# A change to a kernel

A Trainium2 kernel in Tile for eight cores. Each change is traced through the code before it is run; then its result is given, and at the end why.

## The inputs

From the reference program:

~~~python
D_MODEL = 1024
BATCH = 1
SEQ = 1024
DEPTH = 1
HEAD_DIM = 64
N_Q_HEADS = D_MODEL // HEAD_DIM
N_KV_HEADS = 2
GQA_GROUP = N_Q_HEADS // N_KV_HEADS
WINDOW = 128
ATTN_WIDTH = N_Q_HEADS * HEAD_DIM
KV_WIDTH = N_KV_HEADS * HEAD_DIM
N_BUCKETS = 32
MAX_DISTANCE = 128
SGU_WIDTH = D_MODEL
SGU_GROUPS = 8
SGU_GROUP_DIM = SGU_WIDTH // SGU_GROUPS
CHUNK = 128
N_BRANCHES = 2
EPS = 1e-6
NEG_INF = -1e30
SPLITS = (ATTN_WIDTH, KV_WIDTH, KV_WIDTH, ATTN_WIDTH, SGU_WIDTH, SGU_WIDTH, SGU_WIDTH, D_MODEL, D_MODEL)
IN_COLS = 2 * ATTN_WIDTH + 2 * KV_WIDTH + 3 * SGU_WIDTH + N_BRANCHES * D_MODEL
kernel_name = "hybrid_swa_sink_gmlp_gated_block"
_drawn_inputs = setup_float32
def setup_float32(seed: int = 0) -> dict:
    key = jax.random.key(0)
    ks = jax.random.split(key, 16)
    f32 = jnp.float32
    nrm = lambda k, shape, s: jax.random.normal(k, shape, f32) * s
    return {
        "x": nrm(ks[0], (BATCH, SEQ, D_MODEL), 1.0),
        "rel_bias": nrm(ks[1], (N_BUCKETS, N_Q_HEADS), 0.5),
        "pre_norm": 1.0 + nrm(ks[2], (DEPTH, D_MODEL), 0.05),
        "post_norm": 1.0 + nrm(ks[3], (DEPTH, D_MODEL), 0.05),
        "w_in": nrm(ks[4], (DEPTH, D_MODEL, IN_COLS), D_MODEL ** -0.5),
        "sinks": nrm(ks[5], (DEPTH, N_Q_HEADS), 0.5),
        "sgu_ln_g": 1.0 + nrm(ks[6], (DEPTH, SGU_WIDTH), 0.05),
        "sgu_ln_b": nrm(ks[7], (DEPTH, SGU_WIDTH), 0.02),
        "w_spatial": nrm(ks[8], (DEPTH, SGU_GROUPS, CHUNK, CHUNK), CHUNK ** -0.5),
        "b_spatial": 1.0 + nrm(ks[9], (DEPTH, SGU_GROUPS, CHUNK), 0.1),
        "w_branch_a": nrm(ks[10], (DEPTH, ATTN_WIDTH, D_MODEL), ATTN_WIDTH ** -0.5),
        "w_branch_b": nrm(ks[11], (DEPTH, SGU_WIDTH, D_MODEL), SGU_WIDTH ** -0.5),
        "w_out": nrm(ks[12], (DEPTH, D_MODEL, D_MODEL), D_MODEL ** -0.5),
    }
def setup_float32(seed=0):
    import zlib
    import numpy as np
    out = dict(_drawn_inputs(seed))
    spreads = {}
    factors = {'sinks': 8.0, 'sgu_ln_g': 2.929, 'sgu_ln_b': 7.314}
    for name, (base, spread) in spreads.items():
        noise = np.random.default_rng([zlib.crc32(name.encode()), seed]).standard_normal(out[name].shape)
        drawn = base * np.exp(spread * noise) if base else spread * noise
        out[name] = __import__('jax').numpy.asarray(drawn.astype(out[name].dtype))
    for name, factor in factors.items():
        out[name] = (out[name] * factor).astype(out[name].dtype)
    return out
def setup_inputs():
    return {k: jnp.asarray(v).astype(jnp.bfloat16) for k, v in setup_float32(0).items()}
~~~

## The kernel

This version passes the check below.

~~~python
import numpy as np
import ml_dtypes
import concourse.bass as bass
from concourse import mybir
from concourse.libnrt import (
    PhysicalAddress,
    get_dma_mask_from_physical,
    logical_to_physical_core_id,
)
BF = mybir.dt.bfloat16
F32 = mybir.dt.float32
ACT = mybir.ActivationFunctionType
ALU = mybir.AluOpType
EPS = 1e-6
NEG = -1e30
WINDOW = 128
N_BUCKETS = 32
MAX_DISTANCE = 128
ROWS = ("core_a", "core_b")
OFF_Q, OFF_K, OFF_V, OFF_GA, OFF_U, OFF_VB, OFF_GB, OFF_MA, OFF_MB = (
    0, 1024, 1152, 1280, 2304, 3328, 4352, 5376, 6400)
def input_shard_spec():
    return {
        "x": (None, ROWS, None),
        "rel_bias": (None, "hbm"),
        "sinks": (None, "hbm"),
        "post_norm": (None, "hbm"),
        "sgu_ln_g": (None, "hbm"),
        "sgu_ln_b": (None, "hbm"),
        "w_spatial": (None, "hbm", None, None),
        "b_spatial": (None, "hbm", None),
        "w_branch_a": (None, None, "hbm"),
        "w_branch_b": (None, None, "hbm"),
        "w_out": (None, None, "hbm"),
    }
def _peer(arm, rank):
    base = arm.logical - arm.logical % 8
    phys = logical_to_physical_core_id(base + rank, arm.node_id_4)
    pa = PhysicalAddress.from_phys(phys, arm.node_id_4)
    return pa, get_dma_mask_from_physical(arm.pa.phys, phys)
def _mask_between(arm, src, dst):
    base = arm.logical - arm.logical % 8
    s = logical_to_physical_core_id(base + src, arm.node_id_4)
    d = logical_to_physical_core_id(base + dst, arm.node_id_4)
    return get_dma_mask_from_physical(s, d)
def _bucket(dist):
    max_exact = N_BUCKETS // 2
    large = max_exact + (np.log(np.maximum(dist, max_exact) / max_exact)
                         / np.log(MAX_DISTANCE / max_exact)
                         * (N_BUCKETS - max_exact)).astype(np.int32)
    large = np.minimum(large, N_BUCKETS - 1)
    return np.where(dist < max_exact, dist, large).astype(np.int32)
def _constants():
    bf = ml_dtypes.bfloat16
    t = np.arange(384)
    dist = 255 - t
    ok = (dist >= 0) & (dist < WINDOW)
    buck = _bucket(np.clip(dist, 0, None))
    onehot = np.zeros((33, 384), np.float32)
    onehot[buck[ok], t[ok]] = 1.0
    onehot[32, ~ok] = 1.0
    flags = np.zeros((8, 128), np.float32)
    flags[0:2] = NEG
    return onehot.astype(bf), flags
def kernel(tc, ins, outs):
    nc = tc.nc
    POOL, SP = mybir.EngineType.Pool, mybir.EngineType.SP
    PE, V, S, G = nc.tensor, nc.vector, nc.scalar, nc.gpsimd
    x, w_in, out = ins["x"], ins["w_in"], outs[0]
    onehot_np, flags_np = _constants()
    onehot_d = nc.inline_tensor(onehot_np, name="c_onehot")
    flags_d = nc.inline_tensor(flags_np, name="c_flags")
    scr = nc.dram_tensor("bias_scr", [8, 384], BF)
    pace_d = nc.dram_tensor("pace_scr", [16, 8], BF)
    pace_f = nc.dram_tensor("pace_scr_f", [16, 8], F32)
    tags = {"w_vb": "wA", "w_o": "wA", "w_q": "wB", "w_ba": "wB", "w_u": "wC", "w_mb": "wC"}
    with (
        tc.sbuf_pool(name="sb", bufs=1) as sb,
        tc.sbuf_pool(name="wk", bufs=2) as wk,
        tc.psum_pool(name="ps", bufs=8) as pp,
        tc.manual_schedule(),
    ):
        x_sb = sb.tile([128, 2, 1024], BF, name="x_sb")
        ident = sb.tile([128, 128], BF, name="ident")
        gTr = sb.tile([8, 128], BF, name="gTr")
        rel = sb.tile([33, 8], BF, name="rel")
        onehot = sb.tile([33, 384], BF, name="onehot")
        warm = sb.tile([128, 256], BF, name="warm")
        V.memset(warm[:], 0.0)
        V.memset(rel[32:33, :], NEG)
        nc.sync.dma_start(out=x_sb[:, 0, :], in_=x[0, 0:128, :])
        nc.scalar.dma_start(out=gTr[:], in_=ins["pre_norm"][0, :].rearrange("(k p) -> k p", p=128))
        nc.scalar.dma_start(out=x_sb[:, 1, :], in_=x[0, 128:256, :])
        flip = sb.tile([128, 128], BF, name="flip")
        causal = sb.tile([128, 128], BF, name="causal")
        ones = sb.tile([128, 128], BF, name="ones")
        G.memset(ones[:], 1.0)
        G.affine_select(out=ident[:], in_=ones[:], pattern=[[1, 128]], base=0, channel_multiplier=-1,
                        compare_op=ALU.is_equal, fill=0.0)
        nc.gpsimd.dma_start(out=rel[0:32, :], in_=ins["rel_bias"][:, :])
        nc.gpsimd.dma_start(out=onehot[:], in_=onehot_d[:, :])
        G.affine_select(out=flip[:], in_=ones[:], pattern=[[1, 128]], base=-127, channel_multiplier=1,
                        compare_op=ALU.is_equal, fill=0.0)
        G.affine_select(out=causal[:], in_=ones[:], pattern=[[1, 128]], base=0, channel_multiplier=-1,
                        compare_op=ALU.is_ge, fill=0.0)
        pid = nc.sync.partition_id()
        half = nc.sync.snap(pid % 2)
        c512 = nc.sync.snap(half * 512)
        r512 = nc.sync.snap(512 - half * 512)
        w_src = w_in[0].rearrange("(k p) c -> p k c", p=128)
        def w_tile(name, width=512):
            return sb.tile([128, 8, width], BF, name=name, tag=tags.get(name, name))
        def load_k(t, off, chunks):
            n = 8 // chunks
            for i in range(chunks):
                nc.sync.dma_start(out=t[:, i * n:(i + 1) * n, :],
                                  in_=w_src[:, i * n:(i + 1) * n, bass.ds(half * 512 + off, 512)])
        def load_c(t, off, width=512, chunks=2, parts=None):
            n = width // chunks
            for i in parts or range(chunks):
                nc.sync.dma_start(out=t[:, :, i * n:(i + 1) * n],
                                  in_=w_src[:, :, bass.ds(half * width + off + i * n, n)])
        def load_rows(t, src):
            for j, off in ((0, c512), (1, r512)):
                nc.sync.dma_start(out=t[:, 4 * j:4 * j + 4, :],
                                  in_=src[0, bass.ds(off, 512), :].rearrange("(k p) c -> p k c", p=128))
        def load(name, shape, src, dtype=BF):
            t = sb.tile(shape, dtype, name=name)
            nc.sync.dma_start(out=t[:], in_=src)
            return t
        w_vb = w_tile("w_vb")
        load_k(w_vb, OFF_VB, 4)
        paces = []
        def pace(src):
            i = len(paces)
            paces.append(src)
            nc.sync.dma_start(out=(pace_f if src.dtype == F32 else pace_d)[i:i + 1, 0:src.shape[-1]], in_=src)
        w_ga, w_ma, w_bb = (w_tile(n) for n in ("w_ga", "w_ma", "w_bb"))
        brev = sb.tile([128, 8, 256], BF, name="brev")
        postg = sb.tile([128, 512], BF, name="postg")
        xr = sb.tile([128, 512], BF, name="xr")
        postgT = sb.tile([128, 4], BF, name="postgT")
        xr2 = sb.tile([128, 2, 256], BF, name="xr2")
        st_own = sb.tile([128, 2, 6], F32, name="st_own")
        st_rem = sb.tile([128, 2, 6], F32, name="st_rem")
        kv_own = sb.tile([128, 2, 192], BF, name="kv_own")
        kv_halo = sb.tile([128, 192], BF, name="kv_halo")
        V.memset(kv_halo[:], 0.0)
        gb_own = sb.tile([128, 4, 256], BF, name="gb_own")
        gb_rem = sb.tile([128, 4, 256], BF, name="gb_rem")
        ga_own = sb.tile([128, 4, 256], BF, name="ga_own")
        ga_rem = sb.tile([128, 4, 256], BF, name="ga_rem")
        blocks = ((0, 128), (128, 64), (192, 64))
        m_own = [sb.tile([128, 4, n], BF, name=f"m_own{i}") for i, (_, n) in enumerate(blocks)]
        m_rem = [sb.tile([128, 4, n], BF, name=f"m_rem{i}") for i, (_, n) in enumerate(blocks)]
        ss_own = [sb.tile([128, 1], F32, name=f"ss_own{i}") for i in range(3)]
        ss_rem = [sb.tile([128, 1], F32, name=f"ss_rem{i}") for i in range(3)]
        fin = [sb.tile([128, 256], BF, name=f"fin{i}") for i in range(2)]
        allr = [[sb.tile([128, 2, 1024] if i == 0 else [128, 1024], BF, name=f"allr{i}{h}") for h in range(2)]
                for i in range(3)]
        shared = [st_rem, kv_halo, gb_rem, ga_rem, *m_rem, *ss_rem, *allr[0], *allr[1], *allr[2]]
        neghalf = sb.tile([128, 2], F32, name="neghalf")
        G.memset(neghalf[:], -0.5)
        ones1 = sb.tile([1, 128], BF, name="ones1")
        V.memset(ones1[:], 1.0)
        scrap = sb.tile([128, 1], F32, name="scrap")
        def rsqrt_pool(dst, src, scale):
            G.tensor_scalar(dst, src, scale, EPS, ALU.mult, ALU.add)
            G.tensor_tensor(dst, dst, neghalf[:, 0:dst.shape[1]], ALU.pow)
        with tc.collective(replica_groups=[list(range(8))], shared_outs=[t[:] for t in shared], sems=16) as cc:
            s_st, s_kv, s_gb, s_ga = cc.sems[0:4]
            s_m, s_s, s_o = cc.sems[4:7], cc.sems[7:10], cc.sems[10:16]
            def to_partner(dst, src, sem):
                for arm in tc.SwitchCoreId([POOL]):
                    pa, mask = _peer(arm, (arm.logical % 8) ^ 1)
                    cc.remote_dma(dst, src, remote_sem=sem, pid=pa.pnc, routing_id=pa.rid, dma_engine_mask=mask)
                cc.wait_inc(sem, 16, acquire=[dst])
            S.activation(scrap[:], ones[:, 0:1], ACT.Gelu)
            wps = pp.tile([128, 512], F32, name="wps", tag="ps")
            for i in range(11):
                PE.matmul(wps[:, 0:256], lhsT=warm[:, 0:128], rhs=warm[:], start=True, stop=True)
            xT = sb.tile([128, 8, 256], BF, name="xT")
            ssq = sb.tile([128, 2], F32, name="ssq")
            rs = sb.tile([128, 2], F32, name="rs")
            diag = sb.tile([128, 2, 128], BF, name="diag")
            gT = sb.tile([128, 8], BF, name="gT")
            ext = sb.tile([8, 384], BF, name="ext")
            def bias_rows():
                eps_ = pp.tile([8, 384], F32, name="eps_", tag="ps")
                PE.matmul(eps_[:], lhsT=rel[:], rhs=onehot[:], start=True, stop=True)
                S.copy(ext[:], eps_[:])
            xps = {}
            for b in range(2):
                sq = wk.tile([128, 1024], BF, name="sq")
                S.activation(sq[:], x_sb[:, b, :], ACT.Square, accum_out=ssq[:, b:b + 1])
                for k4 in range(2):
                    ps = xps[k4, b] = pp.tile([128, 4, 128], BF, name="xps", tag="ps")
                    for k in range(4):
                        kk = 4 * k4 + k
                        PE.transpose(ps[:, k, :], x_sb[:, b, kk * 128:(kk + 1) * 128], ident[:])
                        if b == 0 and kk == 1:
                            gps = pp.tile([128, 8], BF, name="gps", tag="ps")
                            PE.transpose(gps[:], gTr[:], ident[0:8, 0:8])
                            V.tensor_copy(gT[:], gps[:])
            for k4 in range(2):
                for b in range(2):
                    V.tensor_tensor(xT[:, 4 * k4:4 * k4 + 4, b * 128:(b + 1) * 128], xps[k4, b][:],
                                    gT[:, 4 * k4:4 * k4 + 4].unsqueeze(2).to_broadcast([128, 4, 128]), ALU.mult)
            bias_rows()
            w_u = w_tile("w_u")
            w_k = w_tile("w_k", 64)
            w_v = w_tile("w_v", 64)
            w_q = w_tile("w_q")
            w_gb = w_tile("w_gb")
            for k in (0, 4):
                nc.sync.dma_start(out=w_u[:, k:k + 4, 0:256],
                                  in_=w_src[:, k:k + 4, bass.ds(half * 512 + OFF_U, 256)])
            load_c(w_k, OFF_K, 64, 1)
            load_c(w_v, OFF_V, 64, 1)
            rsqrt_pool(rs[:], ssq[:], 1.0 / 1024)
            for b in range(2):
                V.tensor_scalar(diag[:, b, :], ident[:], rs[:, b:b + 1], None, ALU.mult)
            rB = sb.tile([128, 256], BF, name="rB")
            hT = sb.tile([128, 8, 256], BF, name="hT")
            vps = [pp.tile([128, 512], F32, name="vps", tag="ps") for _ in range(2)]
            for k in range(0, 8, 2):
                for b in range(2):
                    for kk in (k, k + 1):
                        PE.matmul(vps[b][:], lhsT=xT[:, kk, b * 128:(b + 1) * 128], rhs=w_vb[:, kk, :],
                                  start=kk == 0, stop=kk == 7)
                    if k == 4 and b == 0:
                        rps = pp.tile([128, 256], F32, name="rps", tag="ps")
                        PE.matmul(rps[:], lhsT=ones[:], rhs=diag[:].rearrange("p b f -> p (b f)"),
                                  start=True, stop=True)
                        S.copy(rB[:], rps[:])
                        for k2 in range(0, 8, 2):
                            V.tensor_tensor(hT[:, k2:k2 + 2, :], xT[:, k2:k2 + 2, :],
                                            rB[:].unsqueeze(1).to_broadcast([128, 2, 256]), ALU.mult)
            nc.sync.dma_start(out=scr[:, :], in_=ext[:])
            load_c(w_q, OFF_Q, parts=(0,))
            for k in (0, 4):
                nc.sync.dma_start(out=w_u[:, k:k + 4, 256:512],
                                  in_=w_src[:, k:k + 4, bass.ds(half * 512 + OFF_U + 256, 256)])
            nc.sync.dma_start(out=brev[:], in_=bass.AP(scr, 0, [[1, 128], [384, 8], [1, 256]]))
            sinks = load("sinks", [128, 8], ins["sinks"][0, :].partition_broadcast(128))
            flag = load("flag", [128, 1], flags_d[bass.ds(pid, 1), :].rearrange("a p -> p a"), F32)
            vg = sb.tile([128, 2, 512], BF, name="vg")
            for b in range(2):
                S.activation(vg[:, b, :], vps[b][:], ACT.Gelu, scale=rs[:, b:b + 1])
                V.bn_stats(st_own[:, b, :], vg[:, b, :])
            def proj_pair(w, i):
                ps = pp.tile([128, 2, 256], F32, name="prj", tag="ps")
                for j in range(2):
                    c = 2 * i + j
                    for k in range(8):
                        PE.matmul(ps[:, j, :], lhsT=w[:, k, c * 128:(c + 1) * 128], rhs=hT[:, k, :],
                                  start=k == 0, stop=k == 7)
                return ps
            w_kd = sb.tile([128, 8, 2, 64], BF, name="w_kd")
            for j in range(2):
                G.tensor_copy(w_kd[:, :, j, :], w_k[:])
            to_partner(st_rem[:], st_own[:], s_st)
            lng = load("lng", [128, 512], ins["sgu_ln_g"][0, :].partition_broadcast(128))
            lnb = load("lnb", [128, 512], ins["sgu_ln_b"][0, :].partition_broadcast(128))
            uT = sb.tile([128, 4, 256], BF, name="uT")
            def proj_u(i):
                ps = proj_pair(w_u, i)
                S.activation(uT[:, 2 * i:2 * i + 2, :], ps[:], ACT.Gelu)
            proj_u(0)
            kps = pp.tile([128, 256], F32, name="kps", tag="ps")
            for k in range(8):
                PE.matmul(kps[:], lhsT=w_kd[:, k, :, :].rearrange("p j d -> p (j d)"), rhs=hT[:, k, :],
                          start=k == 0, stop=k == 7)
            V.tensor_copy(kv_own[:, :, 0:128], kps[:].rearrange("p (b f) -> p b f", b=2))
            vvps = pp.tile([128, 2, 64], F32, name="vvps", tag="ps")
            for b in range(2):
                for k in range(8):
                    PE.matmul(vvps[:, b, :], lhsT=hT[:, k, b * 128:(b + 1) * 128], rhs=w_v[:, k, :],
                              start=k == 0, stop=k == 7)
            V.tensor_copy(kv_own[:, :, 128:192], vvps[:])
            pace(kv_own[0:1, 1, 128:136])
            load_c(w_q, OFF_Q, parts=(1,))
            load_c(w_ga, OFF_GA, parts=(0,))
            load_c(w_ga, OFF_GA, parts=(1,))
            for arm in tc.SwitchCoreId([POOL]):
                me = arm.logical % 8
                if me < 6:
                    pa, mask = _peer(arm, me + 2)
                    cc.remote_dma(kv_halo[:], kv_own[:, 1, :], remote_sem=s_kv, pid=pa.pnc, routing_id=pa.rid,
                                  dma_engine_mask=mask)
                if me >= 2:
                    cc.wait_inc(s_kv, bin(_mask_between(arm, me - 2, me)).count("1"), acquire=[kv_halo[:]])
            qT = sb.tile([128, 4, 256], BF, name="qT")
            ps = proj_pair(w_q, 0)
            S.activation(qT[:, 0:2, ::-1], ps[:], ACT.Copy, scale=0.125)
            wsp = load("wsp", [128, 4, 128], ins["w_spatial"][0].rearrange("g t s -> t g s"))
            bsrow = load("bsrow", [1, 512], ins["b_spatial"][0].rearrange("g t -> (g t)").unsqueeze(0))
            load_c(w_gb, OFF_GB, parts=(0,))
            sinkf = sb.tile([128, 8], F32, name="sinkf")
            V.tensor_copy(sinkf[:], sinks[:])
            bias0 = sb.tile([128, 8, 256], BF, name="bias0")
            S.activation(bias0[:, :, 0:128], brev[:, :, 0:128], ACT.Identity, bias=flag[:])
            proj_u(1)
            S.activation(scrap[:], ones[:, 0:1], ACT.Exp)
            load_c(w_gb, OFF_GB, parts=(1,))
            mv = sb.tile([128, 2, 2], F32, name="mv")
            st = sb.tile([128, 2, 12], F32, name="st")
            V.tensor_copy(st[:, :, 0:6], st_own[:])
            V.tensor_copy(st[:, :, 6:12], st_rem[:])
            for b in range(2):
                V.bn_aggr(mv[:, b, :], st[:, b, :])
            lrs = sb.tile([128, 2], F32, name="lrs")
            rsqrt_pool(lrs[:], mv[:, :, 1], 1.0)
            vn = sb.tile([128, 2, 512], BF, name="vn")
            vc = sb.tile([128, 2, 512], BF, name="vc")
            G.tensor_copy(bias0[:, :, 128:256], brev[:, :, 128:256])
            for b in range(2):
                V.tensor_scalar(vc[:, b, :], vg[:, b, :], mv[:, b, 0:1], lrs[:, b:b + 1], ALU.subtract, ALU.mult)
            G.tensor_tensor(vc[:], vc[:], lng[:].unsqueeze(1).to_broadcast([128, 2, 512]), ALU.mult)
            G.tensor_tensor(vn[:], vc[:], lnb[:].unsqueeze(1).to_broadcast([128, 2, 512]), ALU.add)
            ug = sb.tile([128, 4, 256], BF, name="ug")
            sga = sb.tile([128, 4, 256], BF, name="sga")
            def gate_pe(w, i):
                ps = proj_pair(w, i)
                th = wk.tile([128, 2, 256], F32, name="th")
                return ps, th
            def gate_act(pair):
                S.activation(pair[1][:], pair[0][:], ACT.Tanh, scale=0.5)
            def gate_dve(pair, dst):
                V.scalar_tensor_tensor(dst, pair[1][:], 1.0, pair[0][:], ALU.add, ALU.mult)
            def gate_b_dve(pair, i):
                gt = wk.tile([128, 2, 256], BF, name="gt")
                gate_dve(pair, gt[:])
                V.tensor_tensor(ug[:, 2 * i:2 * i + 2, :], uT[:, 2 * i:2 * i + 2, :], gt[:], ALU.mult)
            scs = {}
            mx = sb.tile([128, 8, 2], F32, name="mx")
            nm = sb.tile([128, 8, 2], F32, name="nm")
            dn = sb.tile([128, 8, 2], F32, name="dn")
            es = sb.tile([128, 8, 2], F32, name="es")
            rr = sb.tile([128, 8, 2], F32, name="rr")
            probs = {}
            def scores(hp):
                pss = [pp.tile([128, 2, 256], F32, name="pss", tag="ps") for _ in range(2)]
                for n in (1, 0):
                    for kb in range(2):
                        for e in range(2):
                            lo = e * 64
                            if n == 0 and kb == 0:
                                rhs = kv_halo[lo:lo + 64, 0:128]
                            else:
                                rhs = kv_own[lo:lo + 64, n - 1 + kb, 0:128]
                            PE.matmul(pss[e][:, n, kb * 128:(kb + 1) * 128],
                                      lhsT=qT[lo:lo + 64, hp, (1 - n) * 128:(2 - n) * 128], rhs=rhs,
                                      start=True, stop=True)
                sc = scs[hp] = wk.tile([128, 2, 2, 256], F32, name="sc", bufs=3)
                return sc, pss
            def row_max(hp, sc, pss):
                hs = slice(2 * hp, 2 * hp + 2)
                for n in (1, 0):
                    for e in range(2):
                        h = 2 * hp + e
                        V.tensor_tensor_reduce(sc[:, e, n, :], pss[e][:, n, :], (bias0, brev)[n][:, h, :], 1.0,
                                               sinkf[:, h:h + 1], ALU.add, ALU.max, mx[:, h, n:n + 1])
                V.tensor_scalar(nm[:, hs, :], mx[:, hs, :], -1.0, None, ALU.mult)
                V.tensor_tensor(es[:, hs, :], nm[:, hs, :],
                                sinkf[:, hs].unsqueeze(2).to_broadcast([128, 2, 2]), ALU.add)
            def exps(hp):
                hs = slice(2 * hp, 2 * hp + 2)
                pr = probs[hp] = wk.tile([128, 4, 256], BF, name="pr")
                S.activation(es[:, hs, :], es[:, hs, :], ACT.Exp)
                for e in range(2):
                    h = 2 * hp + e
                    for n in range(2):
                        S.activation(pr[:, 2 * e + n, :], scs[hp][:, e, n, :], ACT.Exp,
                                     bias=nm[:, h, n:n + 1], accum_out=dn[:, h, n:n + 1])
            def normalise(hp):
                hs = slice(2 * hp, 2 * hp + 2)
                pr = probs[hp]
                pn = wk.tile([128, 4, 256], BF, name="pn")
                V.tensor_tensor(dn[:, hs, :], dn[:, hs, :], es[:, hs, :], ALU.add)
                V.reciprocal(rr[:, hs, :], dn[:, hs, :])
                for e in range(2):
                    for n in range(2):
                        V.tensor_scalar(pn[:, 2 * e + n, :], pr[:, 2 * e + n, :],
                                        rr[:, 2 * hp + e, n:n + 1], None, ALU.mult)
                probs[hp] = pn
            def transpose_p(hp):
                pT = wk.tile([128, 2, 2, 2, 128], BF, name="pT")
                halves = []
                for e in range(2):
                    tps = pp.tile([128, 2, 2, 128], F32, name="tps", tag="ps")
                    for n in range(2):
                        for kb in range(2):
                            PE.matmul(tps[:, n, kb, :], lhsT=probs[hp][:, 2 * e + n, kb * 128:(kb + 1) * 128],
                                      rhs=flip[:], start=True, stop=True)
                    halves.append(tps)
                for e in range(2):
                    S.copy(pT[:, e], halves[e][:])
                probs[hp] = pT
            def attend(hp):
                pT = probs[hp]
                ops_ = pp.tile([128, 256], F32, name="ops_", tag="ps")
                for n in range(2):
                    for kb in range(2):
                        vsrc = kv_halo[:, 128:192] if (n == 0 and kb == 0) else kv_own[:, n - 1 + kb, 128:192]
                        for e in range(2):
                            PE.matmul(ops_[e * 64:(e + 1) * 64, n * 128:(n + 1) * 128], lhsT=vsrc,
                                      rhs=pT[:, e, n, kb, :], start=kb == 0, stop=kb == 1)
                V.tensor_tensor(ga_own[:, hp, :], ops_[:], sga[:, hp, :], ALU.mult)
            tA = sb.tile([128, 2, 4, 128], F32, name="tA")
            tB = sb.tile([128, 2, 4, 128], F32, name="tB")
            def merge_gate(w, t, b):
                ps = pp.tile([128, 4, 128], F32, name="mps", tag="ps")
                for c in range(4):
                    for k in range(8):
                        PE.matmul(ps[:, c, :], lhsT=w[:, k, c * 128:(c + 1) * 128],
                                  rhs=hT[:, k, b * 128:(b + 1) * 128], start=k == 0, stop=k == 7)
                S.activation(t[:, b], ps[:], ACT.Tanh, scale=0.5)
            def half_sum(ps, w, src, r0, n, j):
                for c in range(4):
                    for k in range(4):
                        PE.matmul(ps[:, c, :], lhsT=w[:, 4 * j + k, c * 128:(c + 1) * 128],
                                  rhs=src[:, k, r0:r0 + n], start=j == 0 and c == 0 and k == 0,
                                  stop=j == 1 and c == 3 and k == 3)
            def branch(w, own, rem, r0, n):
                ps = pp.tile([128, 4, n], F32, name="yps", tag="ps")
                half_sum(ps, w, own, r0, n, 0)
                half_sum(ps, w, rem, r0, n, 1)
                return ps
            def branch_b(i):
                r0, n = blocks[i]
                ls = slice(r0 % 128, r0 % 128 + n)
                ps = branch(w_bb, gb_own, gb_rem, r0, n)
                mb = wk.tile([128, 4, n], BF, name="mb", tag="mb")
                V.scalar_tensor_tensor(mb[:], tB[:, r0 // 128, :, ls], 1.0, ps[:], ALU.add, ALU.mult)
                return mb
            def branch_a(i, mb):
                r0, n = blocks[i]
                ls = slice(r0 % 128, r0 % 128 + n)
                ps = branch(w_ba, ga_own, ga_rem, r0, n)
                ma = wk.tile([128, 4, n], BF, name="ma", tag="ma")
                V.scalar_tensor_tensor(ma[:], tA[:, r0 // 128, :, ls], 1.0, ps[:], ALU.add, ALU.mult)
                V.tensor_tensor(m_own[i][:], ma[:], mb[:], ALU.add)
                to_partner(m_rem[i][:], m_own[i][:], s_m[i])
            ops = {}
            def square_sum(i, ps, width):
                sq = wk.tile([128, width], BF, name="osq", tag="osq")
                S.activation(sq[:], ps[:], ACT.Square, scale=0.25 / 32, accum_out=ss_own[i][:])
                to_partner(ss_rem[i][:], ss_own[i][:], s_s[i])
            def out_wide():
                ps = ops[0] = pp.tile([128, 512], F32, name="outps", tag="ps")
                for k in range(8):
                    src = m_own[0] if k < 4 else m_rem[0]
                    PE.matmul(ps[:], lhsT=src[:, k % 4, :], rhs=w_o[:, k, :], start=k == 0, stop=k == 7)
                square_sum(0, ps, 512)
            def out_own(i):
                ops[i] = pp.tile([128, 4, 64], F32, name="outT", tag="ps")
                half_sum(ops[i], w_o, m_own[i], 0, 64, 0)
            def out_rem(i):
                half_sum(ops[i], w_o, m_rem[i], 0, 64, 1)
                sqT = wk.tile([128, 4, 64], BF, name="sqT")
                S.activation(sqT[:], ops[i][:], ACT.Square, scale=0.25 / 32)
                ogT = wk.tile([128, 4, 64], BF, name="ogT")
                V.scalar_tensor_tensor(ogT[:], ops[i][:], 0.25, postgT[:].unsqueeze(2).to_broadcast([128, 4, 64]),
                                       ALU.mult, ALU.mult)
                return sqT, ogT
            def sums(i, sqT):
                tot = pp.tile([128, 1], F32, name="tot", tag="ps")
                for hh in range(2):
                    for c in range(4):
                        PE.matmul(tot[64 * hh:64 * hh + 64, :], lhsT=sqT[:, c, :], rhs=ones[:, 0:1],
                                  start=c == 0, stop=c == 3)
                S.copy(ss_own[i][:], tot[:])
                to_partner(ss_rem[i][:], ss_own[i][:], s_s[i])
                se = wk.tile([128, 1], F32, name="se")
                V.tensor_scalar(se[:], tot[:], EPS, None, ALU.add)
                return se
            def turn(ogT):
                tr = pp.tile([128, 2, 128], BF, name="tr", tag="ps")
                for c in range(4):
                    hh = c // 2
                    PE.transpose(tr[64 * hh:64 * hh + 64, c % 2, :], ogT[:, c, :], ident[:])
                return tr
            def finish_wide():
                og = wk.tile([128, 512], F32, name="og")
                V.scalar_tensor_tensor(og[:], ops[0][:], 0.25, postg[:], ALU.mult, ALU.mult)
                ors = wk.tile([128, 1], F32, name="ors0")
                G.tensor_tensor(ors[:], ss_own[0][:], ss_rem[0][:], ALU.add)
                rsqrt_pool(ors[:], ors[:], 1.0)
                V.scalar_tensor_tensor(allr[0][0][:, 0, 0:512], og[:], ors[:], xr[:], ALU.mult, ALU.add)
            def gather_wide():
                for arm in tc.SwitchCoreId([POOL]):
                    me = arm.logical % 8
                    if me:
                        pa, mask = _peer(arm, 0)
                        r, c = me >> 1, me & 1
                        cc.remote_dma(allr[0][r // 2][:, r % 2, c * 512:(c + 1) * 512], allr[0][0][:, 0, 0:512],
                                      remote_sem=s_o[r // 2],
                                      pid=pa.pnc, routing_id=pa.rid, dma_engine_mask=mask)
            def write_wide(r2):
                for arm in tc.SwitchCoreId([POOL, SP]):
                    if arm.logical % 8 == 0:
                        n = sum(bin(_mask_between(arm, s, 0)).count("1")
                                for s in range(max(1, 4 * r2), 4 * r2 + 4))
                        cc.wait_inc(s_o[r2], n, acquire=[allr[0][r2][:]])
                        nc.sync.dma_start(
                            out=out[0].rearrange("(r b p) f -> b p r f", b=2, p=128)[0, :, 2 * r2:2 * r2 + 2, :],
                            in_=allr[0][r2][:])
            def finish_half(i, se, tr):
                sd = wk.tile([128, 1], F32, name="sd")
                S.activation(sd[:], ss_rem[i][:], ACT.Sqrt, bias=se[:])
                ors = wk.tile([128, 1], F32, name="ors")
                V.reciprocal(ors[:], sd[:])
                f = fin[i - 1]
                V.scalar_tensor_tensor(f[:], tr[:].rearrange("p j f -> p (j f)"), ors[:], xr2[:, i - 1, :],
                                       ALU.mult, ALU.add)
                for hh in range(2):
                    V.tensor_copy(allr[i][0][0:64, hh * 256:hh * 256 + 256], f[64 * hh:64 * hh + 64, :])
                for arm in tc.SwitchCoreId([POOL, SP]):
                    me = arm.logical % 8
                    pa, mask = _peer(arm, 0)
                    r, c = me >> 1, me & 1
                    sem = s_o[2 * i + r // 2]
                    if me:
                        for hh in range(2):
                            col = c * 512 + hh * 256
                            cc.remote_dma(allr[i][r // 2][64 * (r % 2):64 * (r % 2) + 64, col:col + 256],
                                          f[64 * hh:64 * hh + 64, :], remote_sem=sem,
                                          pid=pa.pnc, routing_id=pa.rid, dma_engine_mask=mask)
                    else:
                        dst = out[0].rearrange("(r b p) f -> b r p f", b=4, p=64)[i + 1]
                        for r2 in range(2):
                            n = sum(2 * bin(_mask_between(arm, s, 0)).count("1")
                                    for s in range(max(1, 4 * r2), 4 * r2 + 4))
                            cc.wait_inc(s_o[2 * i + r2], n, acquire=[allr[i][r2][:]])
                            nc.sync.dma_start(out=dst[2 * r2:2 * r2 + 2], in_=allr[i][r2][:])
            def mix():
                for i in range(2):
                    ps = pp.tile([128, 2, 2, 128], F32, name="mixps", tag="ps")
                    for j in range(2):
                        g = 2 * i + j
                        for n in range(2):
                            PE.matmul(ps[:, j, n, :], lhsT=vn[:, n, g * 128:(g + 1) * 128], rhs=wmT[:, g, :],
                                      start=True, stop=False)
                            PE.matmul(ps[:, j, n, :], lhsT=ones1[:], rhs=bsrow[:, g * 128:(g + 1) * 128],
                                      start=False, stop=True)
                    V.tensor_tensor(gb_own[:, 2 * i:2 * i + 2, :], ps[:].rearrange("p j n t -> p j (n t)"),
                                    ug[:, 2 * i:2 * i + 2, :], ALU.mult)
                to_partner(gb_rem[:], gb_own[:], s_gb)
            w_ba = w_tile("w_ba")
            w_mb = w_tile("w_mb")
            w_o = w_tile("w_o")
            s0 = scores(0)
            s1 = scores(1)
            row_max(0, *s0)
            exps(0)
            row_max(1, *s1)
            psq = proj_pair(w_q, 1)
            ga0 = gate_pe(w_ga, 0)
            gate_act(ga0)
            load_c(w_mb, OFF_MB)
            exps(1)
            V.tensor_scalar(qT[:, 2:4, ::-1], psq[:], 0.125, None, ALU.mult)
            normalise(0)
            gate_dve(ga0, sga[:, 0:2, :])
            ga1 = gate_pe(w_ga, 1)
            gate_act(ga1)
            load_c(w_ma, OFF_MA)
            load_rows(w_bb, ins["w_branch_b"])
            s2 = scores(2)
            normalise(1)
            gate_dve(ga1, sga[:, 2:4, :])
            row_max(2, *s2)
            transpose_p(0)
            gb0 = gate_pe(w_gb, 0)
            gate_act(gb0)
            transpose_p(1)
            attend(0)
            wps2 = pp.tile([128, 4, 128], BF, name="wps2", tag="ps")
            for g in range(4):
                PE.transpose(wps2[:, g, :], wsp[:, g, :], ident[:])
            wmT = sb.tile([128, 4, 128], BF, name="wmT")
            V.tensor_tensor(wmT[:], wps2[:], causal[:].unsqueeze(1).to_broadcast([128, 4, 128]), ALU.mult)
            exps(2)
            s3 = scores(3)
            row_max(3, *s3)
            gate_b_dve(gb0, 0)
            gb1 = gate_pe(w_gb, 1)
            load_rows(w_ba, ins["w_branch_a"])
            gate_act(gb1)
            attend(1)
            normalise(2)
            exps(3)
            gate_b_dve(gb1, 1)
            mix()
            transpose_p(2)
            merge_gate(w_mb, tB, 0)
            normalise(3)
            attend(2)
            transpose_p(3)
            merge_gate(w_ma, tA, 0)
            attend(3)
            to_partner(ga_rem[:], ga_own[:], s_ga)
            pace(ga_own[0:1, 3, 0:8])
            load_rows(w_o, ins["w_out"])
            nc.sync.dma_start(out=postg[:], in_=ins["post_norm"][0, :].partition_broadcast(128))
            nc.sync.dma_start(out=postgT[:], in_=ins["post_norm"][0, :].rearrange("(c p) -> p c", p=128))
            nc.sync.dma_start(out=xr[:], in_=x[0, 0:128, bass.ds(c512, 512)])
            for hh in range(2):
                nc.sync.dma_start(out=xr2[64 * hh:64 * hh + 64, :, :],
                                  in_=x[0, 128:256, :].rearrange("(j p) c -> p j c", j=2)[
                                      :, :, bass.ds(c512 + hh * 256, 256)])
            mb0 = branch_b(0)
            branch_a(0, mb0)
            merge_gate(w_mb, tB, 1)
            out_wide()
            merge_gate(w_ma, tA, 1)
            S.activation(scrap[:], ones[:, 0:1], ACT.Sqrt)
            finish_wide()
            gather_wide()
            branch_a(1, branch_b(1))
            pace(m_own[1][0:1, 3, 0:8])
            write_wide(0)
            branch_a(2, branch_b(2))
            out_own(1)
            sq1, og1 = out_rem(1)
            out_own(2)
            se1 = sums(1, sq1)
            sq2, og2 = out_rem(2)
            tr1 = turn(og1)
            se2 = sums(2, sq2)
            tr2 = turn(og2)
            pace(ss_own[2][0:1, 0:1])
            write_wide(1)
            finish_half(1, se1, tr1)
            finish_half(2, se2, tr2)
~~~

## The check

Each version is built for the chip and then run in the instruction-level simulator with its race detector on. The run must end, and the outputs must be finite and agree with the reference within bounds. A version can fail by a data race, a semaphore race, a deadlock, NaN or inf, wrong values, a read of memory that it has not written, or a refusal by the build. The simulator fills memory that was never written with NaN and refuses most reads of bytes that still belong to an earlier tile. Tile gives a tile its slot at its first write; tiles of one tag take their slots in the order in which the code first writes them, while other ready work may be reordered; a deadlock over slots is found when the kernel is built.

## Change 1, to the kernel above

~~~diff
--- before.py
+++ after.py
@@ -161,8 +161,6 @@
         shared = [st_rem, kv_halo, gb_rem, ga_rem, *m_rem, *ss_rem, *allr[0], *allr[1], *allr[2]]
         neghalf = sb.tile([128, 2], F32, name="neghalf")
         G.memset(neghalf[:], -0.5)
-        ones1 = sb.tile([1, 128], BF, name="ones1")
-        V.memset(ones1[:], 1.0)
         scrap = sb.tile([128, 1], F32, name="scrap")
         def rsqrt_pool(dst, src, scale):
             G.tensor_scalar(dst, src, scale, EPS, ALU.mult, ALU.add)
@@ -208,15 +206,14 @@
                                     gT[:, 4 * k4:4 * k4 + 4].unsqueeze(2).to_broadcast([128, 4, 128]), ALU.mult)
             bias_rows()
             w_u = w_tile("w_u")
-            w_k = w_tile("w_k", 64)
-            w_v = w_tile("w_v", 64)
+            w_kv = w_tile("w_kv", 128)
             w_q = w_tile("w_q")
             w_gb = w_tile("w_gb")
             for k in (0, 4):
                 nc.sync.dma_start(out=w_u[:, k:k + 4, 0:256],
                                   in_=w_src[:, k:k + 4, bass.ds(half * 512 + OFF_U, 256)])
-            load_c(w_k, OFF_K, 64, 1)
-            load_c(w_v, OFF_V, 64, 1)
+            for j, off in ((0, OFF_K), (1, OFF_V)):
+                nc.sync.dma_start(out=w_kv[:, :, 64 * j:64 * j + 64], in_=w_src[:, :, bass.ds(half * 64 + off, 64)])
             rsqrt_pool(rs[:], ssq[:], 1.0 / 1024)
             for b in range(2):
                 V.tensor_scalar(diag[:, b, :], ident[:], rs[:, b:b + 1], None, ALU.mult)
@@ -248,17 +245,16 @@
             for b in range(2):
                 S.activation(vg[:, b, :], vps[b][:], ACT.Gelu, scale=rs[:, b:b + 1])
                 V.bn_stats(st_own[:, b, :], vg[:, b, :])
-            def proj_pair(w, i):
+            def proj_pair(w, i, between=None):
                 ps = pp.tile([128, 2, 256], F32, name="prj", tag="ps")
                 for j in range(2):
                     c = 2 * i + j
                     for k in range(8):
                         PE.matmul(ps[:, j, :], lhsT=w[:, k, c * 128:(c + 1) * 128], rhs=hT[:, k, :],
                                   start=k == 0, stop=k == 7)
+                    if j == 0 and between:
+                        between()
                 return ps
-            w_kd = sb.tile([128, 8, 2, 64], BF, name="w_kd")
-            for j in range(2):
-                G.tensor_copy(w_kd[:, :, j, :], w_k[:])
             to_partner(st_rem[:], st_own[:], s_st)
             lng = load("lng", [128, 512], ins["sgu_ln_g"][0, :].partition_broadcast(128))
             lnb = load("lnb", [128, 512], ins["sgu_ln_b"][0, :].partition_broadcast(128))
@@ -269,15 +265,17 @@
             proj_u(0)
             kps = pp.tile([128, 256], F32, name="kps", tag="ps")
             for k in range(8):
-                PE.matmul(kps[:], lhsT=w_kd[:, k, :, :].rearrange("p j d -> p (j d)"), rhs=hT[:, k, :],
-                          start=k == 0, stop=k == 7)
-            V.tensor_copy(kv_own[:, :, 0:128], kps[:].rearrange("p (b f) -> p b f", b=2))
-            vvps = pp.tile([128, 2, 64], F32, name="vvps", tag="ps")
-            for b in range(2):
-                for k in range(8):
-                    PE.matmul(vvps[:, b, :], lhsT=hT[:, k, b * 128:(b + 1) * 128], rhs=w_v[:, k, :],
-                              start=k == 0, stop=k == 7)
-            V.tensor_copy(kv_own[:, :, 128:192], vvps[:])
+                PE.matmul(kps[:], lhsT=w_kv[:, k, :], rhs=hT[:, k, :], start=k == 0, stop=k == 7)
+            vT = sb.tile([128, 256], BF, name="vT")
+            S.copy(vT[64:128, :], kps[64:128, :])
+            for j in range(2):
+                V.tensor_copy(kv_own[64 * j:64 * j + 64, :, 0:128], kps[0:64, :].rearrange("p (b f) -> p b f", b=2))
+            vvps = pp.tile([128, 2, 64], BF, name="vvps", tag="ps")
+            def turn_v():
+                for b in range(2):
+                    PE.transpose(vvps[:, b, :], vT[64:128, b * 128:(b + 1) * 128], ident[64:128, 64:128])
+                V.tensor_copy(kv_own[:, :, 128:192], vvps[:])
+            ps = proj_pair(w_q, 0, turn_v)
             pace(kv_own[0:1, 1, 128:136])
             load_c(w_q, OFF_Q, parts=(1,))
             load_c(w_ga, OFF_GA, parts=(0,))
@@ -291,10 +289,10 @@
                 if me >= 2:
                     cc.wait_inc(s_kv, bin(_mask_between(arm, me - 2, me)).count("1"), acquire=[kv_halo[:]])
             qT = sb.tile([128, 4, 256], BF, name="qT")
-            ps = proj_pair(w_q, 0)
             S.activation(qT[:, 0:2, ::-1], ps[:], ACT.Copy, scale=0.125)
             wsp = load("wsp", [128, 4, 128], ins["w_spatial"][0].rearrange("g t s -> t g s"))
-            bsrow = load("bsrow", [1, 512], ins["b_spatial"][0].rearrange("g t -> (g t)").unsqueeze(0))
+            bsrow = sb.tile([128, 128], BF, name="bsrow")
+            nc.sync.dma_start(out=bsrow[0:128:32, :], in_=ins["b_spatial"][0])
             load_c(w_gb, OFF_GB, parts=(0,))
             sinkf = sb.tile([128, 8], F32, name="sinkf")
             V.tensor_copy(sinkf[:], sinks[:])
@@ -535,15 +533,20 @@
                             cc.wait_inc(s_o[2 * i + r2], n, acquire=[allr[i][r2][:]])
                             nc.sync.dma_start(out=dst[2 * r2:2 * r2 + 2], in_=allr[i][r2][:])
             def mix():
+                mps = []
                 for i in range(2):
                     ps = pp.tile([128, 2, 2, 128], F32, name="mixps", tag="ps")
+                    mps.append(ps)
                     for j in range(2):
                         g = 2 * i + j
                         for n in range(2):
                             PE.matmul(ps[:, j, n, :], lhsT=vn[:, n, g * 128:(g + 1) * 128], rhs=wmT[:, g, :],
-                                      start=True, stop=False)
-                            PE.matmul(ps[:, j, n, :], lhsT=ones1[:], rhs=bsrow[:, g * 128:(g + 1) * 128],
-                                      start=False, stop=True)
+                                      start=j == 0 and n == 0, stop=False)
+                for g in (0, 2, 1, 3):
+                    row = slice(32 * g, 32 * g + 1)
+                    PE.matmul(mps[g // 2][:, g % 2], lhsT=ones[row, :], rhs=bsrow[row, :].unsqueeze(1).to_broadcast([1, 2, 128]),
+                              start=False, stop=g % 2 == 1)
+                for i, ps in enumerate(mps):
                     V.tensor_tensor(gb_own[:, 2 * i:2 * i + 2, :], ps[:].rearrange("p j n t -> p j (n t)"),
                                     ug[:, 2 * i:2 * i + 2, :], ALU.mult)
                 to_partner(gb_rem[:], gb_own[:], s_gb)
@@ -619,7 +622,6 @@
             finish_wide()
             gather_wide()
             branch_a(1, branch_b(1))
-            pace(m_own[1][0:1, 3, 0:8])
             write_wide(0)
             branch_a(2, branch_b(2))
             out_own(1)
~~~

### Trace

1. The hunks, in diff order.
 - `ones1` and its memset are removed.
 - `w_k` and `w_v` (64 wide) become one tile `w_kv` [128, 8, 128], filled by two DMAs.
 - `proj_pair` gains `between`. `w_kd` and its two GpSimd copies go.
 - K and V share one projection into `kps`. `vT` [128, 256] is new, `vvps` becomes BF and is written by transposes, and `proj_pair(w_q, 0, turn_v)` moves ahead of the pace.
 - The old `proj_pair(w_q, 0)` line goes.
 - `bsrow` goes from [1, 512] to [128, 128], written on partitions 0, 32, 64 and 96.
 - `mix` changes its start flags and issues four one-row bias matmuls after both tiles' main products.
 - `pace(m_own[1]...)` is removed.

2. Names and space. `ones1` was read only in `mix`, which now reads `ones`, filled by `G.memset(ones[:], 1.0)` on all 128 partitions. `w_k`, `w_v` and `w_kd` have no remaining readers. Per partition, `w_k` and `w_v` (2048 B) become `w_kv` (2048 B). `w_kd` (2048 B) and `ones1` (256 B) go, `bsrow` falls from 1024 to 256 B, and `vT` adds 512 B. Space shrinks.

3. Does the joint projection put K and V in the right rows? At j=0 the DMA fills columns 0:64 from `OFF_K + 64*half`; at j=1 it fills 64:128 from `OFF_V + 64*half`. With `lhsT=w_kv[:, k, :]`, `kps` rows 0:64 are K dims and rows 64:128 are V dims, over 256 tokens. The old `w_kd` gave K twice; now the loop copies `kps[0:64]` to `kv_own[0:64]` and to `kv_own[64:128]`. The second copy moves 64 partitions on VectorE, with one PSUM input and a 64-row span at each end. `finish_half` also moves rows from 64 to 0 with the same instruction. The values agree.

4. `S.copy(vT[64:128, :], kps[64:128, :])` reads quadrants 2 and 3, while VectorE reads 0 and 1. The Trainium skill page on PSUM says that different quadrants of a bank may be accessed at once, so even if these ran together the bank would not collide. Only `vT[64:128]` is read later, so its unwritten lower half is harmless.

5. `turn_v`: for b=0 and b=1 the input is `vT[64:128, 128 columns]`, and the identity is `ident[64:128, 64:128]`, a true 64×64 identity block. The output is [128, 64] in BF, matching the input dtype. Both transposes are on row tile 64 and write disjoint, even-length columns of one bank. The transpose never accumulates, so its clearing of the bits costs nothing. The copy yields `kv_own[token, b, 128 + d]`, as before.

6. Does interleaving disturb the `prj` tile? After j=0's eight matmuls, `between()` writes another bank (`vvps`), then j=1 starts with `start=k == 0` and clears bits, not j=0's data. First writes run `kps`, `prj`, `vvps`. The transposes wait on `S.copy`, which waits on `kps` alone, and that copy precedes any ACT wait on `prj`. The `w_q` part 0 load (columns 0:256) was issued on SP before this point, and c=0,1 read just those columns. No cycle arises, and `ps` is not rebound before the `qT` activation.

7. The halo send follows `turn_v`'s copy in program order, and the pace reads `kv_own` after its writer. The removed `w_kd` copies on Pool carried no wait that another access depends on. Closed.

8. `bsrow[0:128:32, :]` has 4 partitions by 128 columns, and `ins["b_spatial"][0]` is [4, 128] after the hbm split. The partition step is in dim 0; the skill's DMA warning concerns later dims. Each matmul reads row 32g only, so every byte read was written.

9. Start flags in `mix`. Tile i: (j=0, n=0) has start true and clears the bank; (0,1), (1,0) and (1,1) find clear bits and overwrite. The bias matmuls with start false find set bits and add over 2×128 columns, in the token layout n, t. The broadcast `unsqueeze(1).to_broadcast([1, 2, 128])` matches `mps[g // 2][:, g % 2]`. The arithmetic is right.

10. Which array rows do the bias matmuls occupy? K=1 operands start at partitions 32g: g=0 at row tile 0, g=2 at 64, g=1 at 32, g=3 at 96. All four starts are ones the skill lists. The banks, in issue order, are `mps[0]`, `mps[1]`, `mps[0]`, `mps[1]`.

11. Can g=0 and g=1 write the same bank at once? The Trainium skill page on TensorE says that matmuls on different row groups run concurrently, with starts about 4 ns apart. A 256-column product streams for about 107 ns even warm. With g=0 at time 0, g=2 starts near 4 ns and g=1 near 8 ns, while g=0 is still writing. g=0 writes columns 0:256 of `mps[0]` and g=1 writes 256:512, in all four quadrants of one bank. g=2 and g=3 do likewise in `mps[1]`. The alternating order puts one other matmul between the pair, which is not a wait.

12. Does anything order that pair? The PSUM page states that different row tiles must not access one bank at the same time, that software must synchronize them, and that disjoint columns still collide. Two TensorE instructions get queue order only, and completion in program order does not separate the write streams. `scores` uses row tiles 0 and 64 but gives each its own bank, `pss[e]`. The old `mix` kept both its full-row products and its K=1 product on row tile 0, all starting at partition 0. No printed line closes this pair.

13. The preceding main products use all 128 rows, overlapping every row group, so they do not offer the same concurrency with the bias matmuls. The VectorE reads follow both bias matmuls of their tile through tracked dependencies.

14. The removed pace only delayed SP. `write_wide(0)` keeps its own `cc.wait_inc(s_o[0], ...)` with its acquire, and the later pace takes a lower row index. Closed.

15. Weighing. Values, slots and semaphores hold. The one open fault is the pair of bias matmuls from different row tiles into each `mixps` bank, with nothing but queue order between them. That points to a reported PSUM bank conflict; the remaining chance of passing lies in the separation by one matmul being accepted.

Verdict before the run: it fails with a data race (chance of passing: 36 in 100).

### Result

The version failed with a data race.

~~~text
concourse.bass_interp.WorkerRaceCondition: Worker process crashed during simulation: 1 (exit code 1), 2 (exit code 1), 3 (exit code 1), 4 (exit code 1), 5 (exit code 1), 6 (exit code 1), 7 (exit code 1), 8 (exit code 1)
Worker 1 raised bass_rust.PsumBankConflict: PSUM bank conflict (core 0): PE WRITE(mixps_1960) and the earlier PE WRITE(mixps_1960) both use PSUM bank 3, partitions 0-31, and nothing orders them: the earlier instruction is PE instruction #522 and engine PE is only synchronized with PE instructions through #440. PSUM collision: two Tensor Engine matmuls from different row tiles (stationary operands at SBUF partitions 0 and 32, tiling mode 32x128) write the same PSUM bank quadrant (partitions 0-127 and 0-127) without ordering. The PE array runs different row tiles of one tiling mode concurrently; [cut]
Prior Instruction I-1970 :  PE Matmult wait:S[DMAHW1_88]>=64 out=[dt.float32@mixps_1960_set:[[512, 128], [1, 256]]] in=[dt.bfloat16@bsrow_1629_set:[[128, 1], [0, 2], [1, 128]], dt.bfloat16@ones_118_set:[[128, 1], [1, 128]]] start_tensor_calc=False stop_tensor_calc=False tile_size=(32, 128) tile_position=(0, 0) ldweights=False  layer=timed_kernel
Current Instruction I-1972 :  PE Matmult out=[dt.float32@mixps_1960_set+256:[[512, 128], [1, 256]]] in=[dt.bfloat16@bsrow_1629_set+4096:[[128, 1], [0, 2], [1, 128]], dt.bfloat16@ones_118_set+4096:[[128, 1], [1, 128]]] start_tensor_calc=False stop_tensor_calc=True tile_size=(32, 128) tile_position=(32, 0) ldweights=False  update:S[PE_88]+=11 layer=timed_kernel
Prior Instruction Traceback:
File "kernel.py", line 598, in kernel
mix()
File "kernel.py", line 547, in mix
PE.matmul(mps[g // 2][:, g % 2], lhsT=ones[row, :], rhs=bsrow[row, :].unsqueeze(1).to_broadcast([1, 2, 128]),
~~~

## Trying a fix

Steps 11 and 12 found this fault. I-1970 is g=0 at row tile 0, and I-1972 is g=1 at row tile 32 (`bsrow` offset 4096); both write `mixps_1960`, bank 3. A repair must keep each bank's two bias matmuls on one row tile.

~~~diff
--- before.py
+++ after.py
@@ -292,6 +292,7 @@
             S.activation(qT[:, 0:2, ::-1], ps[:], ACT.Copy, scale=0.125)
             wsp = load("wsp", [128, 4, 128], ins["w_spatial"][0].rearrange("g t s -> t g s"))
-            bsrow = sb.tile([128, 128], BF, name="bsrow")
-            nc.sync.dma_start(out=bsrow[0:128:32, :], in_=ins["b_spatial"][0])
+            bsrow = sb.tile([128, 256], BF, name="bsrow")
+            nc.sync.dma_start(out=bsrow[0:128:64, :],
+                              in_=ins["b_spatial"][0].rearrange("(i j) t -> i (j t)", i=2))
             load_c(w_gb, OFF_GB, parts=(0,))
             sinkf = sb.tile([128, 8], F32, name="sinkf")
@@ -544,6 +545,8 @@
                                       start=j == 0 and n == 0, stop=False)
                 for g in (0, 2, 1, 3):
-                    row = slice(32 * g, 32 * g + 1)
-                    PE.matmul(mps[g // 2][:, g % 2], lhsT=ones[row, :], rhs=bsrow[row, :].unsqueeze(1).to_broadcast([1, 2, 128]),
+                    row = slice(64 * (g // 2), 64 * (g // 2) + 1)
+                    col = slice(128 * (g % 2), 128 * (g % 2) + 128)
+                    PE.matmul(mps[g // 2][:, g % 2], lhsT=ones[row, :],
+                              rhs=bsrow[row, col].unsqueeze(1).to_broadcast([1, 2, 128]),
                               start=False, stop=g % 2 == 1)
                 for i, ps in enumerate(mps):
~~~

Groups 0 and 1 now use row tile 0 for `mps[0]`, and groups 2 and 3 use row tile 64 for `mps[1]`, so row tiles that overlap in time write different banks. Each row holds its two groups' 256 biases. `bsrow` grows by 256 B, less than the change freed. The strided two-row load is new, and a fault after PE instruction 522, such as one from the removed pace, could still show. Passing is likely. Chance of passing: 83 in 100.

The patched version passed the check.

The run confirms the cause in the simulator; the patched version was not run on a chip. The patch cures the fault: each `mixps` bank now takes its bias matmuls from one row tile, the second bank included. It gives up two of the four row tiles, and with them the overlap between one bank's two bias matmuls. It adds no wait. The sentence before the patch that a repair must keep each bank's two bias matmuls on one row tile was too strict: a real wait between them, or a bank for each, would also keep them apart. The joint K/V projection, the new start flags and the removed pace passed along with it, but no run tested any of them alone.

## Why change 1 failed

The rule is in the message and in the Trainium skill page on PSUM: different row tiles may not access one bank at the same time, and software must synchronize them. Before the change the one-row matmuls read `ones1` and `bsrow` on partition 0, which kept them on one row tile. For two such writes that page measured, on a chip, error 1004 at four or more fp32 columns per matmul and silently wrong sums at 1–2.

The trace in hindsight. The forecast was right, by the right cause. Steps 10 to 12 decided it, and they hold. The message does not name the second pair, g=2 and g=3; the same reasoning covers it, but no run showed it.

The patched version leaves the joint K/V projection, `turn_v` and the start flags of the main products as they were, so the simulator accepts steps 3 to 6 and the clear-then-add scheme of step 9; for the chip that settles nothing. Step 13, on full-row products before one-row ones, likewise raised no objection, with the second bank's bias now on row tile 64. Step 15's doubt, whether one matmul between the pair would be accepted, is settled for the check: it is not.

To carry over. When K=1 or other short-contraction matmuls are spread over partitions 0, 32, 64 and 96, list the PSUM bank and the 32-partition quadrants each row tile writes; two row tiles of one tiling mode that write one quadrant of one bank need a real wait or an explicit drain between them, and neither disjoint columns nor an interposed matmul supplies one.
